# A change to a kernel

A Trainium2 kernel in raw Bass. Each change is traced through the code before it is run; then its result is given, and at the end why.

## The inputs

From the reference program:

~~~python
D_MODEL = 1024
BATCH = 1
SEQ = 512
DEPTH = 1
PLE_DIM = 256
D_MIX = D_MODEL
W_GRP = D_MIX // 4
N_HEADS_GRP = 4
HEAD_DIM = W_GRP // N_HEADS_GRP
GMLP_CHUNK = 128
RGLRU_CONV = 4
RGLRU_C = 8.0
HGRN_CHUNK = 64
POOL_WINDOWS = (2, 4, 8, 16)
D_FF = 2816
FFN_CONV = 3
EPS = 1e-6
COLS_A = 2 * W_GRP
COLS_B = 2 * W_GRP
COLS_C = 4 * W_GRP
COLS_D = W_GRP
OFF_B = COLS_A
OFF_C = OFF_B + COLS_B
OFF_D = OFF_C + COLS_C
D_PROJ = OFF_D + COLS_D
DEPTH_2 = 2
HEAD_DIM_2 = 64
ATTN_Q_HEADS = 8
ATTN_KV_HEADS = 2
ATTN_GROUP = ATTN_Q_HEADS // ATTN_KV_HEADS
ATTN_WIDTH = ATTN_Q_HEADS * HEAD_DIM_2
ATTN_KV_WIDTH = ATTN_KV_HEADS * HEAD_DIM_2
WINDOW = 128
ATTN_BLOCK = 128
RWKV_HEADS = 8
RWKV_WIDTH = RWKV_HEADS * HEAD_DIM_2
DECAY_LORA = 64
ICLR_LORA = 64
GATE_LORA = 128
RWKV_SIZES = (RWKV_WIDTH, RWKV_WIDTH, RWKV_WIDTH, DECAY_LORA, ICLR_LORA, GATE_LORA)
RWKV_COLS = sum(RWKV_SIZES)
RWKV_LN_EPS = 64e-5
RET_HEADS = 8
RET_WIDTH = RET_HEADS * HEAD_DIM_2
RET_CHUNK = 128
def setup_inputs(seed=0):
    out = dict(first_inputs(seed))
    for name, value in second_inputs(seed + 1).items():
        if name != "x":
            out[name + "_2"] = value
    return out
def setup_inputs(seed=0):
    import zlib
    import numpy as np
    out = dict(_drawn_inputs(seed))
    spreads = {}
    factors = {'a_ln_g': 8.0,
     'a_ln_b': 7.787,
     'b_ba': 8.0,
     'b_bx': 8.0,
     'c_norm_g': 5.286,
     'norm2_g': 2.71,
     'norm3_g': 26.327,
     'attn_q_norm_g_2': 8.0,
     'attn_k_norm_g_2': 8.0,
     'attn_sinks_2': 147.906,
     'rwkv_w2_2': 8.0,
     'rwkv_a0_2': 3.614,
     'rwkv_k_k_2': 7.183,
     'rwkv_k_a_2': 5.912,
     'rwkv_lnx_g_2': 6.065,
     'rwkv_lnx_b_2': 5.984,
     'norm2_g_2': 2.706}
    for name, (base, spread) in spreads.items():
        noise = np.random.default_rng([zlib.crc32(name.encode()), seed]).standard_normal(out[name].shape)
        drawn = base * np.exp(spread * noise) if base else spread * noise
        out[name] = jnp.asarray(drawn.astype(out[name].dtype))
    for name, factor in factors.items():
        out[name] = (out[name] * factor).astype(out[name].dtype)
    return out
~~~

## The kernel

This version passes the check below. Parts that the changes do not touch are left out, as marked.

~~~python
from contextlib import ExitStack
import numpy as np
import concourse.bass as bass
from concourse import mybir
F32, F32R, U32 = mybir.dt.float32, mybir.dt.float32r, mybir.dt.uint32
ACT, ALU = mybir.ActivationFunctionType, mybir.AluOpType
AX = mybir.AxisListType
P = 128
T = 512
NT = T // P
D = 1024
DC = D // P
LAYERS = 2
HD = 64
CH = 64
FFC = 2816 // P
# ... lines 17 to 23 left out
RW_PAIRS, RET_PAIRS, AT_PAIRS = 7, 8, 3
LAYER_PAIRS = RW_PAIRS + RET_PAIRS + AT_PAIRS + O_PAIRS + X_OUT + FFN_PAIRS
G_N1, G_N2, G_N3, G_FIN, G_L = 0, 1, 2, 3, 4
V_MU, V_W0, V_A0, V_KK, V_KA, V_RK, V_LNG, V_LNB, V_GQ, V_GK, V_SINK = 0, 14, 18, 22, 26, 30, 34, 38, 42, 43, 44
# ... lines 28 to 80 left out
def build(nc, dram, out):
    ctx = ExitStack()
    with ctx:
        at = [16512]
        def place(name, shape, dt=F32, offset=None):
            n = 4 * int(np.prod(shape))
            if offset is None:
                offset = at[0]
                at[0] += (n + 31) // 32 * 32
            return nc.alloc_sbuf_tensor_at(name, [P, *shape], dt, offset=offset), offset
        x, _ = place("x", (DC, T))
        xg_hi, _ = place("xg_hi", (DC, T), F32R)
        xg_lo, _ = place("xg_lo", (DC, T), F32R)
        junk, _ = place("junk", (1,))
        raw, _ = place("raw", (2, DC * P))
        w_hi, _ = place("w_hi", (2, DC * P), F32R)
        w_lo, _ = place("w_lo", (2, DC * P), F32R)
        rstd, _ = place("rstd", (T,))
        sumsq, sumsq_at = place("sumsq", (T,))
        K = {}
# ... lines 101 to 105 left out
        z, _ = place("z", (18, T))
        y_hi, _ = place("y_hi", (DC, T), F32R)
        y_lo, _ = place("y_lo", (DC, T), F32R)
# ... lines 109 to 115 left out
        att, _ = place("att", (2, 2, 4, P))
        sml, _ = place("sml", (64,))
# ... lines 118 to 127 left out
        z_rt, rt_at = place("z_rt", (16, T))
        scratch = at[0]
        C4 = 4 * 4 * T
        y1_hi, _ = place("y1_hi", (4, T), F32R, offset=rw_at)
        y1_lo, _ = place("y1_lo", (4, T), F32R, offset=rw_at + C4)
        z_at, _ = place("z_at", (6, T), offset=rw_at + 2 * C4)
        y2_hi, _ = place("y2_hi", (4, T), F32R, offset=rt_at)
        y2_lo, _ = place("y2_lo", (4, T), F32R, offset=rt_at + C4)
        hid_hi, _ = place("hid_hi", (DC, T), F32R, offset=rt_at)
        hid_lo, _ = place("hid_lo", (DC, T), F32R, offset=rt_at + 2 * C4)
        emb_at = base + 24 * 1024
        emb_hi, _ = place("emb_hi", (2, T), F32R, offset=emb_at)
        emb_lo, _ = place("emb_lo", (2, T), F32R, offset=emb_at + C4 // 2)
        emb, _ = place("emb", (2, T), F32, offset=emb_at + C4)
        assert emb_at + 3 * C4 // 2 <= rt_at and base + 4 * sum(int(np.prod(shape)) for _, shape in FIRST) <= emb_at
        rw = {}
        for name, shape in (("kk", (T,)), ("sq", (T,)), ("kp", (T,)), ("a", (T,)), ("Lr", (T,)), ("Dl", (T,)), ("eM", (T,)),
# ... lines 145 to 147 left out
            if name in ("X", "Y"):
                over = at[0]
                other, size = (("T", (NT, 2, HD)) if name == "X" else ("S", (2 * NT, HD)))
                rw[other], _ = place("rw_" + other, size, offset=over)
# ... lines 152 to 154 left out
        mixed, _ = place("mixed", (DC, T))
        ffn = {}
        for name in ("sq", "t", "act", "h"):
            ffn[name], h_at = place("ffn_" + name, (T,))
# ... lines 159 to 161 left out
        rstd_fin, sumsq_fin = z_rt[:, 15, :], z_rt[:, 14, :]
        at[0] = mixer
        rt = {}
        for name, shape in (("t1", (4, P)), ("t2", (4, P)), ("qr", (4, P)), ("kr", (4, P)), ("qx", (4, P)),
                            ("kz", (T,)), ("vt", (T,)), ("R", (4, P)), ("o", (4, P)), ("ST", (2, 4, P)), ("sq", (4, P)),
                            ("gs", (4, P))):
            rt[name], _ = place("rt_" + name, shape)
# ... lines 169 to 176 stand in the diff
        at[0] = max(end_rt, at[0])
        an["k"], _ = place("an_k", (2, P + T))
        assert at[0] <= 229376, at[0]
        at[0] = mixer
        an["rs"], _ = place("an_rs", (4, T))
        an["sq"], _ = place("an_sq", (5, T))
        assert at[0] <= end_rt, at[0]
        acc = [ctx.enter_context(nc.psum_tensor(f"acc{s}", [P, T], F32)) for s in range(2)]
        bank = [ctx.enter_context(nc.psum_tensor(f"bank{s}", [P, T], F32)) for s in range(6)]
# ... lines 186 to 200 left out
        pool_turn, act_turn, pe_turn, dve_turn = sem("pool_turn"), sem("act_turn"), sem("pe_turn"), sem("dve_turn")
        s1 = {n: sem("b1_" + n) for n in (
            "z", "vT", "iev", "act1", "vn", "wm", "sv", "conv", "ri", "sig", "la", "ea", "mlt", "scan", "hx", "hl", "lf", "lv",
            "ex", "qk", "sc", "scev", "free", "ed", "edx", "kh", "qe", "khT", "khv", "o", "kv", "st", "on", "os", "osq", "pool", "dwy", "sqr",
            "gel", "sil")}
        s2 = {n: sem("rw_" + n) for n in (
            "z", "lora_in", "wa", "sig", "kks", "L", "exp", "nrm_in", "nrm", "rn", "root", "kh", "ops", "tr", "tok",
# ... lines 208 to 216 stand in the diff
            return ap.unsqueeze(2).to_broadcast([ap.shape[0], ap.shape[1], n])
        def mid(ap, n):
            return ap.unsqueeze(1).to_broadcast([ap.shape[0], n, ap.shape[1]])
        def r3(ap, k):
            return ap.rearrange("p (a b) -> p a b", a=k)
        def bits(ap):
            return ap.bitcast(F32)
        def tile_of(t, a, k, n):
            return t[:, a:a + k, bass.ts(n, P)]
        block = ctx.enter_context(nc.Block())
        @block.sync
        def _(sp):
            def load(pairs, names, I0, index=None, from_pair=0):
                def one(i):
                    for s in range(2):
# ... lines 232 to 234 left out
                        sp.sem_inc(pe_turn, 1)
                        sp.dma_start(raw[:, s, 0:n], src[i + from_pair, s] if len(src.shape) == 4 else src[i + from_pair]).then_inc(raw_in[s], 16)
                with sp.Fori(0, pairs) as i:
# ... lines 238 to 255 left out
            with sp.Fori(0, LAYERS) as l:
                I = B1_PAIRS + l * LAYER_PAIRS
                sp.dma_start(K["vec2"][:], dram["vec2"][l]).then_inc(layer_in, 16)
# ... lines 259 to 262 left out
                sp.wait_ge(s2["done"], l * NT + NT)
                sp.sem_inc(pe_turn, 1)
# ... lines 265 to 276 left out
        def _(pool):
            for s in range(2):
                pool.sem_inc(w_split[s], 1)
            def split_pair(widths, I):
                for s in range(2):
# ... lines 282 to 285 left out
                    nc.gpsimd.tensor_scalar(w_hi[:, s, 0:n], raw[:, s, 0:n], 1.0, 0.0, ALU.mult, ALU.add).then_inc(w_half[s], 1)
# ... lines 287 to 372 left out
        def _(pe):
# ... lines 374 to 376 left out
            def mm(o, a, b, first, last, shared=False):
                return nc.tensor.matmul(o, a, b, start=first, stop=last, skip_group_check=shared)
            def slot(s, I, a, chunks, early=False):
                hi, lo = a
                if early:
                    pe.wait_ge(w_half[s], I + 1)
                else:
                    pe.wait_ge(w_split[s], I + 2)
                pe.wait_ge(acc_free[s], I + 1)
                pe.sem_inc(pe_turn, 1)
                n = len(chunks)
                for m, v in ((0, hi), (0, lo), (1, hi)):
                    w = (w_hi, w_lo)[m]
                    if early and m == 1:
                        pe.wait_ge(w_split[s], I + 2)
                        pe.sem_inc(pe_turn, 1)
                    for k, c in enumerate(chunks):
                        last = mm(acc[s][:], w[:, s, k * P:(k + 1) * P], v[:, c, :], v is hi and m == 0 and k == 0, m == 1 and k == n - 1)
                    if v is lo:
                        last.then_inc(hi_done[s], 1)
                last.then_inc(slot_done[s], 1)
            def late(s, I, a, chunks, ready, count, order=None):
                pe.wait_ge(w_split[s], I + 2)
                pe.wait_ge(acc_free[s], I + 1)
                pe.sem_inc(pe_turn, 1)
                n = len(chunks)
                for i, k in enumerate(order or range(n)):
                    w, c = slice(k * P, (k + 1) * P), chunks[k]
                    pe.wait_ge(ready, count + i + 1)
                    pe.sem_inc(pe_turn, 1)
# ... lines 407 to 448 left out
            xg, hid, yy, em = (xg_hi, xg_lo), (hid_hi, hid_lo), (y_hi, y_lo), (emb_hi, emb_lo)
            y1, y2, four = (y1_hi, y1_lo), (y2_hi, y2_lo), range(4)
            full = range(DC)
            def stats(count):
                pe.wait_ge(sumsq_ready, count)
                pe.sem_inc(pe_turn, 1)
# ... lines 455 to 464 left out
            def head_sums(o, v):
                return mm(o, K["headones"][:], v, True, True)
# ... lines 467 to 473 left out
            def transposed(b, src):
# ... lines 475 to 478 left out
                last.then_inc(s1["vT"], 1)
# ... lines 480 to 506 left out
            for lev in range(8):
                pe.wait_ge(s1["qk"], lev + 1)
                for half in range(2):
# ... lines 510 to 521 left out
                    last.then_inc(s1["sc"], 1)
# ... lines 523 to 534 left out
                            last = nc.tensor.transpose(o, z[:, 8 + j, n * P:(n + 1) * P], K["ident"][:])
                    last.then_inc(s1["khT"], 1)
                if lev == KV_LEV:
# ... lines 538 to 542 left out
                    last.then_inc(s1["kv"], 1)
            pe.wait_ge(s1["st"], NT - 1)
# ... lines 545 to 561 left out
            for j in range(2):
                pe.wait_ge(s1["osq"], j + 1)
                head_sums(bank[j][:], m1["ta"][:, j, :]).then_inc(s1["on"], 1)
# ... lines 565 to 575 left out
            with pe.Fori(0, LAYERS) as l:
                I = B1_PAIRS + l * LAYER_PAIRS
                def after(name, j, k, per):
                    pe.wait_ge(s2[name], l * 4 * per + j * per + k)
                    pe.sem_inc(pe_turn, 1)
                def part(s, I, lo, hi):
                    for k in range(lo, hi):
                        if k == 0:
                            pe.wait_ge(w_half[s], I + 1)
                            pe.sem_inc(pe_turn, 1)
                            pe.wait_ge(acc_free[s], I + 1)
                            pe.sem_inc(pe_turn, 1)
                        if k == 2 * DC:
                            pe.wait_ge(w_split[s], I + 2)
                            pe.sem_inc(pe_turn, 1)
# ... lines 591 to 605 left out
                def sums(j):
# ... lines 607 to 609 left out
                    head_sums(bank[1][:], rw["bon"][:]).then_inc(s2["nrm"], 1)
                def mean(j):
                    after("ysb", j, 1, 1)
                    head_sums(bank[2][:], z_rw[:, 4 + j, :]).then_inc(s2["ysum"], 1)
                def variance(j):
                    after("ysq", j, 1, 1)
                    head_sums(bank[3][:], rw["Lr"][:]).then_inc(s2["yvar"], 1)
                    mm(bank[4][:], K["g2"][:, j, :], z_rw[:, 13, :], True, True).then_inc(s2["gate"], 1)
                def rwkv_pair(j):
                    F = I + 2 * j
# ... lines 620 to 629 left out
                        nc.tensor.transpose(bank[0][:, n * P:(n + 1) * P], z_rw[:, 8 + j, n * P:(n + 1) * P], K["ident"][:])
# ... lines 631 to 639 left out
                    last.then_inc(s2["sc"], 1)
# ... lines 641 to 650 left out
                    last.then_inc(s2["sc"], 1)
# ... lines 652 to 751 left out
                pe.sem_inc(pe_turn, 1)
                pe.wait_ge(layer_in, load_wait * (1 + len(RWKV)) * (l + 1))
                pe.sem_inc(pe_turn, 1)
                lora(0)
                with pe.Fori(3, 5) as i:
                    for s in range(2):
                        slot(s, I + i, xg, full)
                sums(0)
                with pe.Fori(5, RW_PAIRS) as i:
                    for s in range(2):
                        slot(s, I + i, xg, full)
# ... lines 763 to 766 left out
                for i in range(AT_PAIRS):
                    slot(0, I + i, xg, full)
                    if i == 0:
                        mean(3)
                    if i > 0:
                        if i == 2:
                            after("done", 3, 1, 1)
                        pe.wait_ge(s4["sq"], AT_PAIRS * l + i)
                        pe.sem_inc(pe_turn, 1)
                        for c in range(2 * i - 2, 2 * i):
                            last = head_sums(bank[c][:], an["sq"][:, c, :])
                        last.then_inc(s4["ss"], 1)
                    slot(1, I + i, xg, full)
                    if i == 0:
                        variance(3)
                I = I + AT_PAIRS
                pe.wait_ge(s4["sq"], AT_PAIRS * l + AT_PAIRS)
                pe.sem_inc(pe_turn, 1)
                head_sums(bank[4][:], an["sq"][:, 4, :])
                for n in range(NT):
                    last = nc.tensor.transpose(bank[5][:, n * P:(n + 1) * P], z_at[:, 5, n * P:(n + 1) * P], K["ident"][:])
                last.then_inc(s4["ss"], 1)
                pe.wait_ge(s4["root"], AT_PAIRS * l + 2)
                pe.sem_inc(pe_turn, 1)
                pe.wait_ge(s2["done"], l * NT + NT)
# ... lines 792 to 824 stand in the diff
                    for h in range(8):
                        j, p = h // 2, h % 2
                        mm(bank[0][p * HD:(p + 1) * HD, j * P:(j + 1) * P], rt["vt"][:, h * HD:(h + 1) * HD],
                           rt["ST"][:, p, j, :], False, h == 7, True)
                    for j in range(4):
# ... lines 830 to 868 stand in the diff
                        for b in range(2):
# ... lines 870 to 875 stand in the diff
                with pe.Fori(0, DC) as j:
                    slot(0, I + j, xg, full)
                    slot(1, I + j, y1, four)
                I = I + DC
                hid0 = FFC + l * (DC + FFC)
# ... lines 881 to 883 left out
        def _(dve):
# ... lines 885 to 887 left out
            def tt(o, a, b, op=ALU.mult):
                return v.tensor_tensor(o, a, b, op)
            def done(s, I):
# ... lines 891 to 895 left out
            def gain_of(g, j):
                return K["gains"][:, g, bass.ds(j, 1)]
# ... lines 898 to 902 left out
            def add_to_x(I0, rounds=None, final=False):
                def low_half(j):
                    dve.wait_ge(hi_ready, rounds + j + 1)
                    tt(sumsq[:], sumsq[:], bank[2 + j % 2][:], ALU.add)
# ... lines 907 to 909 left out
                for j in range(DC):
                    done(j % 2, I0 + j // 2)
                    tt(x[:, j, :], x[:, j, :], acc[j % 2][:], ALU.add).then_inc(acc_free[j % 2], 1)
# ... lines 913 to 922 left out
            def scaled(s, I, dst):
                done(s, I)
                return tt(dst, acc[s][:], rstd[:])
            def hidden(j, gate, val, h=None):
                h = ffn["h"][:] if h is None else h
                tt(h, gate, val)
                dve.drain()
                splitted(hid_hi[:, j, :], hid_lo[:, j, :], h).then_inc(hid_ready, 1)
            def swiglu(I, pre0, rounds):
                for k, n in enumerate(PARTS):
                    with dve.Fori(0, n) as i:
# ... lines 934 to 936 left out
                        scaled(1, I + i, ffn["sq"][:]).then_inc(acc_free[1], 1)
                        dve.drain()
                        dve.wait_ge(h_act, pre0 + i + 1)
                        hidden(i, ffn["act"][:], ffn["sq"][:])
                    I, pre0 = I + n, pre0 + n
                    dve.drain()
                    last = k == len(PARTS) - 1
                    add_to_x(I, rounds if last else None, last); I = I + X_OUT
# ... lines 945 to 950 stand in the diff
            for c in range(DC):
                dve.wait_ge(x_in[c], load_wait)
                v.tensor_scalar(ffn["t"][:], x[:, c, :], K["gains"][:, G_N1, c:c + 1], None, ALU.mult)
                dve.drain()
                splitted(xg_hi[:, c, :], xg_lo[:, c, :], ffn["t"][:]).then_inc(xg_ready, 1)
                dve.wait_ge(squared, c + 1)
                tt(sumsq[:], sumsq[:], mixed[:, c, :], ALU.add)
# ... lines 958 to 962 left out
            def take(i, dst):
                for s in range(2):
                    scaled(s, i, dst[:, s, :]).then_inc(acc_free[s], 1)
# ... lines 966 to 976 left out
            for j in range(2):
                v.tensor_scalar(m1["ta"][:, j, :], m1["td"][:, j, 16:16 + T], col(U_CW + 4 * j + 3), col(U_CB + j), ALU.mult, ALU.add)
            dve.drain()
            for k in range(3):
                for j in range(2):
                    v.scalar_tensor_tensor(m1["ta"][:, j, :], m1["td"][:, j, 13 + k:13 + k + T], col(U_CW + 4 * j + k),
                                           m1["ta"][:, j, :], ALU.mult, ALU.add)
# ... lines 984 to 993 left out
            tt(K["ws"][:], K["ws"][:], mid(K["causal"][:], 4)).then_inc(s1["wm"], 1)
# ... lines 995 to 1023 left out
            st = sml[:, 24:48].rearrange("p (n c) -> p n c", n=NT)
# ... lines 1025 to 1095 left out
            def chosen(lev):
                for half in range(2):
                    dve.wait_ge(s1["sc"], 2 * lev + half + 1)
# ... lines 1099 to 1102 left out
            def added(tiles):
                if 0 in tiles:
                    dve.wait_ge(s1["kv"], 1)
                    ms(z[:, 8:10, :])
                    dve.drain()
                for n in tiles:
# ... lines 1109 to 1118 left out
                    dve.sem_inc(s1["st"], 1)
# ... lines 1120 to 1122 left out
            for lev in range(7):
# ... lines 1124 to 1126 left out
                if lev == 1:
                    dve.wait_ge(s1["vT"], 2)
# ... lines 1129 to 1245 left out
            vec2 = K["vec2"]
            def pcol(k, n=4):
                return vec2[:, k:k + n]
            with dve.Fori(0, LAYERS) as l:
# ... lines 1250 to 1268 left out
                def after(name, j, k, per):
                    dve.wait_ge(s2[name], l * 4 * per + j * per + k)
                def say(name, k=1):
                    dve.drain()
                    dve.sem_inc(s2[name], k)
                def in_chunks(ap):
                    return ap.rearrange("p (i t) -> p i t", t=CH)
                kk, sq, kp, ra, Lr, Dl, eM, bon = (rw[k][:] for k in ("kk", "sq", "kp", "a", "Lr", "Dl", "eM", "bon"))
# ... lines 1277 to 1317 left out
                def rwkv_pair(j):
                    F = I + 2 * j
                    def take(s, k):
                        scaled(s, F + k, z_rt[:, 4 * j + 2 * k + s, :]).then_inc(acc_free[s], 1)
# ... lines 1322 to 1425 left out
                def normalise_queries(i):
                    dve.wait_ge(s4["root"], AT_PAIRS * l + i + 1)
                    for c in (2 * i, 2 * i + 1):
                        v.scalar_tensor_tensor(z_at[:, c, :], z_at[:, c, :], pcol(V_GQ, 1), an["rs"][:, c, :], ALU.mult, ALU.mult)
                for i in range(AT_PAIRS):
                    for s in range(2):
                        scaled(s, I + i, z_at[:, 2 * i + s, :]).then_inc(acc_free[s], 1)
# ... lines 1433 to 1435 left out
                    for c in (2 * i, 2 * i + 1):
                        if c < 5:
                            tt(an["sq"][:, c, :], z_at[:, c, :], z_at[:, c, :])
                    dve.drain()
                    dve.sem_inc(s4["sq"], 1)
                    if i > 0:
                        normalise_queries(i - 1)
                I = I + AT_PAIRS
                def gate(i, first):
                    scaled(0, first + i, ffn["t"][:]).then_inc(acc_free[0], 1)
                    dve.drain()
                    dve.sem_inc(o_gate, 1)
                def branch(i, first, dst):
                    dve.wait_ge(o_sig, l * O_PAIRS + i + 1)
                    done(1, first + i)
                    tt(dst, acc[1][:], ffn["act"][:]).then_inc(acc_free[1], 1)
                    dve.drain()
                O = I
                dve.wait_ge(retat_in, load_wait * len(RETAT) * (l + 1))
# ... lines 1455 to 1535 stand in the diff
                        dve.drain()
                        v.tensor_reduce(an["mx"][:, hs], an["s"][:, p], AX.X, ALU.max)
                        dve.drain()
                        tt(an["mx"][:, hs], an["mx"][:, hs], pcol(V_SINK + 4 * p, 4), ALU.max)
# ... lines 1540 to 1564 stand in the diff
                    tt(ffn["h"][:], ffn["h"][:], mixed[:, j, :], ALU.add)
                    dve.drain()
                    splitted(hid_hi[:, j, :], hid_lo[:, j, :], ffn["h"][:]).then_inc(hid_ready, 1)
                I = I + O_PAIRS
                dve.drain()
# ... lines 1570 to 1576 left out
        def _(act):
            def fn(o, i, f, **kw):
                return nc.scalar.activation(o, i, f, **kw)
            def rsqrt(o, sums, n, eps=None):
                if eps is None:
                    fn(o, sums, ACT.Ln)
                else:
                    fn(o, sums, ACT.Ln, scale=1.0 / n, bias=K["eps"][:, eps:eps + 1])
                act.drain()
                return fn(o, o, ACT.Exp, scale=-0.5)
# ... lines 1587 to 1591 left out
            def roots(count, load=True):
# ... lines 1593 to 1595 left out
                act.sem_inc(act_turn, 1)
                rsqrt(rstd[:], bank[5][:], D, 0).then_inc(root_ready, 1)
            def high_halves(added, gain):
                table(LOG_EXP)
                for j in range(DC):
                    act.wait_ge(x_ready, added + j + 1)
                    act.sem_inc(act_turn, 1)
# ... lines 1603 to 1606 left out
            def gates(n, pre0, f, name, src="t"):
                table(name)
                with act.Fori(0, n) as i:
                    act.wait_ge(h_pre, pre0 + i + 1)
                    act.sem_inc(act_turn, 1)
# ... lines 1612 to 1618 left out
            rsqrt(rstd[:], bank[5][:], D, 0).then_inc(root_ready, 1)
# ... lines 1620 to 1635 left out
            act.wait_ge(s1["vT"], 1)
# ... lines 1637 to 1653 left out
            rsqrt(sml[:, 0:4], ag[:, :, 1], 1, 0).then_inc(s1["sqr"], 1)
# ... lines 1655 to 1668 left out
            for lev in range(7):
# ... lines 1670 to 1672 left out
                if lev == 0:
                    act.wait_ge(s1["vT"], 2)
# ... lines 1675 to 1727 left out
            with act.Fori(0, LAYERS) as l:
# ... lines 1729 to 1731 left out
                act.sem_inc(act_turn, 1)
                fn(z_rw[0:HD, 12, :], z_rw[0:HD, 12, :], ACT.Tanh)
                fn(z_rw[:, 13, :], z_rw[:, 13, :], ACT.Sigmoid).then_inc(s2["lora_in"], 1)
                vec2 = K["vec2"]
                def after(name, j, k, per):
                    act.wait_ge(s2[name], l * 4 * per + j * per + k)
                    act.sem_inc(act_turn, 1)
# ... lines 1739 to 1744 left out
                def keys(j):
                    fn(rw["kk"][:], z_rw[:, 4 + j, :], ACT.Identity, scale=vcol(V_KK + j))
                    fn(rw["sq"][:], z_rw[:, 4 + j, :], ACT.Square, scale=vcol(V_KK + j)).then_inc(s2["kks"], 1)
# ... lines 1748 to 1753 left out
                def spread(j):
# ... lines 1755 to 1757 left out
                    rsqrt(rw["Lr"][:], bank[3][:], HD, 1).then_inc(s2["yroot"], 1)
                def rwkv_pair(j):
# ... lines 1760 to 1768 left out
                    rsqrt(rw["sq"][:], rw["sq"][:], 1).then_inc(s2["root"], 1)
# ... lines 1770 to 1773 left out
                    fn(rw["tokK"][:].rearrange("p n e -> p (n e)"), bank[5][:], ACT.Copy).then_inc(s2["tok"], 1)
# ... lines 1775 to 1779 left out
                    for lev in range(1, 6):
                        for p in range(2):
# ... lines 1782 to 1785 left out
                            fn(rw["G"][:, p].rearrange("p n t -> p (n t)"), bank[3 + p][:, 0:T // 2], ACT.Copy).then_inc(s2["gev"], 1)
                        if lev == 1:
                            after("w", j, 1, 1)
                            fn(rw["AW"][:].rearrange("p n h s e -> p (n h) s e")[:, :, 1, :], r3(bank[5][:], 8), ACT.Copy).then_inc(s2["wev"], 1)
# ... lines 1790 to 1795 left out
                    fn(rw["AU"][:, 0].rearrange("p n s t -> p (n s t)"), bank[0][:], ACT.Copy).then_inc(s2["auev"], 1)
                    after("tq", j, 1, 1)
                    for c in range(2):
                        last = fn(rw["T"][:, :, c, :], r3(bank[c][:], NT)[:, :, HD:P], ACT.Copy)
# ... lines 1800 to 1803 left out
                act.sem_inc(act_turn, 1)
# ... lines 1805 to 1811 left out
                def gate_sigmoid(i):
                    act.wait_ge(o_gate, l * O_PAIRS + i + 1)
                    act.sem_inc(act_turn, 1)
                    fn(ffn["act"][:], ffn["t"][:], ACT.Sigmoid).then_inc(o_sig, 1)
                def root_of(count, pairs):
                    act.wait_ge(s4["ss"], AT_PAIRS * l + count)
                    act.sem_inc(act_turn, 1)
# ... lines 1819 to 1823 left out
                    return last
                for i in range(2):
                    root_of(i + 1, [(an["rs"][:, c, :], c) for c in (2 * i, 2 * i + 1)]).then_inc(s4["root"], 1)
                root_of(3, [(an["k"][:, 0, P:], 4)])
                fn(z_at[:, 5, :], bank[5][:], ACT.Copy).then_inc(s4["root"], 1)
# ... lines 1829 to 1868 stand in the diff
                            fn(s1h, s1h, ACT.Exp, bias=an["nm"][:, h:h + 1], accum_out=an["sum"][:, h:h + 1])
                        act.drain()
                        act.sem_inc(s4["p"], 1)
                    table(SIGMOID)
# ... lines 1873 to 1879 stand in the diff
                    table(EXP_TANH)
                table(SIGMOID)
                with act.Fori(0, DC) as i:
                    gate_sigmoid(2 * DC + i)
                high_halves(3 * DC + 2 * DC * l, G_L + 1 + 2 * l)
# ... lines 1885 to 1897 left out
def block_diagonal(w):
    o = np.zeros((P, 2, P), w.dtype)
    for h in range(4):
        p = slice((h % 2) * HD, (h % 2 + 1) * HD)
        o[p, h // 2, p] = w[h]
    return o
def lay_out(a):
# ... lines 1905 to 1915 left out
    both = [c for j in range(FFC) for c in (j, FFC + j)]
# ... lines 1917 to 1938 left out
    for l in range(LAYERS):
# ... lines 1940 to 1950 left out
        gate, up = slots(w["w_ffn_gate"]).reshape(FFC, P, DC * P), slots(w["w_ffn_up"]).reshape(FFC, P, DC * P)
# ... lines 1952 to 1979 left out
~~~

## The check

Each version is built for the chip and then run in the instruction-level simulator with its race detector on. The run must end, and the outputs must be finite and agree with the reference within bounds. A version can fail by a data race, a semaphore race, a deadlock, NaN or inf, wrong values, a read of memory that it has not written, or a refusal by the build. The simulator fills memory that was never written with NaN and refuses most reads of bytes that still belong to an earlier tile.

## Change 1, to the kernel above

~~~diff
--- before.py
+++ after.py
@@ -169,8 +169,6 @@
         end_rt = at[0]
         at[0] = mixer
         an = {}
-        an["q"], _ = place("an_q", (4, P), offset=h_at)
-        an["kw"], _ = place("an_kw", (2, 2 * P), offset=sumsq_at)
         for name, shape in (("v", (2, P)), ("s", (2, 4, 2 * P)), ("pT", (8, 2, P)), ("o", (4, P)), ("mx", (8,)),
                             ("nm", (8,)), ("sum", (8,)), ("es", (8,))):
             an[name], _ = place("an_" + name, shape)
@@ -208,9 +206,9 @@
             "sc", "scev", "g1", "tl", "y", "yi", "g", "xt", "gev", "w", "wev", "au", "auev", "tq", "tev", "qev", "dd", "y0", "st",
             "yo", "ysb", "ysum", "yc", "ysq", "yvar", "yroot", "gate", "done")}
         s3 = {n: sem("rt_" + n) for n in (
-            "z", "sw", "vf", "vT", "rot", "sc", "st", "ktr", "kz", "vt", "o", "rev", "osb", "osum", "root", "silu", "done")}
+            "z", "sw", "vT", "rot", "sc", "st", "ktr", "kz", "vt", "o", "rev", "osb", "osum", "root", "silu", "done")}
         s4 = {n: sem("an_" + n) for n in (
-            "sq", "ss", "root", "kn", "qc", "sc", "mx", "p", "pn", "pT", "pTe", "o", "done")}
+            "sq", "ss", "root", "kn", "kc", "sc", "mx", "p", "pn", "pT", "pTe", "o", "done")}
         o_gate, o_sig = sem("o_gate"), sem("o_sig")
         load_wait = 16
         def bc(ap, n):
@@ -792,33 +790,47 @@
                 pe.sem_inc(pe_turn, 1)
                 pe.wait_ge(retat_in, load_wait * len(RETAT) * (l + 1))
                 pe.sem_inc(pe_turn, 1)
-                with pe.Fori(0, NT) as n:
-                    it, F = l * NT + n, I + 2 * n
-                    def after(name, k, per=1):
-                        pe.wait_ge(s3[name], it * per + k)
-                        pe.sem_inc(pe_turn, 1)
-                    pe.wait_ge(s3["z"], l + 1)
-                    after("rev", 1, 2)
+                O = I
+                def after(sems, name, n, k=1, per=1):
+                    pe.wait_ge(sems[name], (l * NT + n) * per + k)
+                    pe.sem_inc(pe_turn, 1)
+                def rotate(n):
+                    after(s3, "rev", n)
                     mm(bank[0][:], K["swap"][:], tile_of(z_rt, 0, 4, n), True, True)
                     mm(bank[1][:], K["swap"][:], tile_of(z_rt, 4, 4, n), True, True).then_inc(s3["sw"], 1)
-                    after("vf", 1)
-                    pe.wait_ge(s4["root"], AT_PAIRS * l + AT_PAIRS)
-                    pe.sem_inc(pe_turn, 1)
+                    if n == 0:
+                        pe.wait_ge(s4["root"], AT_PAIRS * l + AT_PAIRS)
+                        pe.sem_inc(pe_turn, 1)
                     for j in range(4):
-                        last = nc.tensor.transpose(bank[5][:, j * P:(j + 1) * P], rt["o"][:, j, :], K["ident"][:])
+                        last = nc.tensor.transpose(bank[5][:, j * P:(j + 1) * P], z_rt[:, 12 + j, n * P:(n + 1) * P], K["ident"][:])
                     last.then_inc(s3["vT"], 1)
+                def attend(n):
+                    after(s4, "kc", n)
+                    for j in range(4):
+                        for p in range(2):
+                            r = slice(p * HD, (p + 1) * HD)
+                            last = mm(bank[2 * p + j // 2][:, (j % 2) * 2 * P:(j % 2 + 1) * 2 * P], z_at[r, j, n * P:(n + 1) * P],
+                                      an["k"][r, j // 2, n * P:(n + 2) * P], True, True)
+                    last.then_inc(s4["sc"], 1)
+                pe.wait_ge(s3["z"], l + 1)
+                pe.sem_inc(pe_turn, 1)
+                rotate(0)
+                for n in range(NT):
+                    F = O + 2 * n
                     slot(0, F, xg, full)
-                    after("rot", 1)
-                    for p in range(2):
-                        r = slice(p * HD, (p + 1) * HD)
-                        for j in range(4):
+                    after(s3, "rot", n)
+                    for j in range(4):
+                        for p in range(2):
+                            r = slice(p * HD, (p + 1) * HD)
                             mm(bank[2 + p][:, j * P:(j + 1) * P], rt["kr"][r, j, :], rt["qr"][r, j, :], True, True)
+                    if n > 0:
+                        after(s3, "root", n - 1)
                     for j in range(4):
                         last = nc.tensor.transpose(bank[4][:, j * P:(j + 1) * P], rt["kr"][:, j, :], K["ident"][:])
                     last.then_inc(s3["sc"], 1)
                     slot(1, F, y1, four)
-                    after("kz", 1)
-                    after("vt", 1)
+                    after(s3, "kz", n)
+                    after(s3, "vt", n)
                     for j in range(4):
                         js = slice(j * P, (j + 1) * P)
                         mm(bank[0][:, js], rt["R"][:, j, :], rt["qx"][:, j, :], j == 0, False, True)
@@ -830,39 +842,33 @@
                         js = slice(j * P, (j + 1) * P)
                         last = mm(bank[1][:, js], rt["kz"][:, js], rt["vt"][:, js], True, True)
                     last.then_inc(s3["o"], 1)
-                    after("osb", 1)
-                    head_sums(bank[5][:], rt["sq"][:].rearrange("p a b -> p (a b)")).then_inc(s3["osum"], 1)
                     slot(0, F + 1, xg, full)
+                    after(s3, "osb", n)
+                    head_sums(bank[4][:], rt["sq"][:].rearrange("p a b -> p (a b)")).then_inc(s3["osum"], 1)
+                    if n < NT - 1:
+                        rotate(n + 1)
+                    else:
+                        after(s3, "rev", NT)
+                        attend(0)
                     slot(1, F + 1, y1, four)
-                I = I + 2 * NT
-                pe.wait_ge(s3["rev"], 2 * (l * NT + NT))
-                pe.sem_inc(pe_turn, 1)
-                with pe.Fori(0, NT) as n:
-                    it, F = l * NT + n, I + 2 * n
-                    def after(name, k, per=1):
-                        pe.wait_ge(s4[name], it * per + k)
+                I = O + 2 * NT
+                for n in range(NT):
+                    F = I + 2 * n
+                    slot(0, F, xg, full)
+                    if n == 0:
+                        pe.wait_ge(s3["done"], l * NT + NT)
                         pe.sem_inc(pe_turn, 1)
-                    after("qc", 1)
-                    for p in range(2):
-                        r = slice(p * HD, (p + 1) * HD)
-                        for j in range(4):
-                            last = mm(bank[2 * p + j // 2][:, (j % 2) * 2 * P:(j % 2 + 1) * 2 * P], an["q"][r, j, :],
-                                      an["kw"][r, j // 2, :], True, True)
-                        last.then_inc(s4["sc"], 1)
-                    slot(0, F, xg, full)
-                    pe.wait_ge(s3["done"], l * NT + NT)
-                    pe.sem_inc(pe_turn, 1)
                     slot(1, F, y2, four)
                     slot(0, F + 1, xg, full)
                     for p in range(2):
-                        after("pn", p + 1, 2)
+                        after(s4, "pn", n, p + 1, 2)
                         for j in range(4):
                             for b in range(2):
                                 last = nc.tensor.transpose(bank[2 * p + j // 2][:, (2 * (j % 2) + b) * P:(2 * (j % 2) + b + 1) * P],
                                                            an["s"][:, p, j, b * P:(b + 1) * P], K["ident"][:])
                         last.then_inc(s4["pT"], 1)
                     slot(1, F + 1, y2, four)
-                    after("pTe", 1)
+                    after(s4, "pTe", n)
                     for h in range(8):
                         j, p = h // 2, h % 2
                         kv = h // 4
@@ -870,6 +876,8 @@
                             last = mm(bank[4][p * HD:(p + 1) * HD, j * P:(j + 1) * P], an["v"][:, b, kv * HD:(kv + 1) * HD],
                                       an["pT"][:, 4 * p + j, b, :], b == 0, b == 1)
                     last.then_inc(s4["o"], 1)
+                    if n < NT - 1:
+                        attend(n + 1)
                 I = I + 2 * NT
                 pe.wait_ge(s4["done"], l * NT + NT)
                 pe.sem_inc(pe_turn, 1)
@@ -945,6 +953,7 @@
                 return I
             def ms(ap, val=0.0):
                 return v.memset(ap, val)
+            dve.sem_inc(s3["rev"], 1)
             ms(sumsq[:])
             dve.wait_ge(keep_in, load_wait * (len(KEEP) - 1))
             dve.drain()
@@ -1455,81 +1464,79 @@
                 ms(rt["R"][:])
                 dve.drain()
                 dve.sem_inc(s3["z"], 1)
-                with dve.Fori(0, NT) as n:
-                    it = l * NT + n
-                    def after(name, k, per=1):
-                        dve.wait_ge(s3[name], it * per + k)
-                    def say(name, k=1):
-                        dve.drain()
-                        dve.sem_inc(s3[name], k)
-                    say("rev")
-                    cosn, sinn = (mid(K[k][:, bass.ts(n, P)], 4) for k in ("cos", "sin"))
-                    for a, dst in ((0, "qr"), (4, "kr")):
-                        tt(rt["t1"][:], tile_of(z_rt, a, 4, n), cosn)
-                        if a == 0:
-                            after("sw", 1)
-                        tt(rt["t2"][:], r3(bank[a // 4][:], 4), sinn)
-                        dve.drain()
-                        tt(rt[dst][:], rt["t1"][:], rt["t2"][:], ALU.add)
-                        dve.drain()
+                def after(sems, name, n, k=1, per=1):
+                    dve.wait_ge(sems[name], (l * NT + n) * per + k)
+                def say(sems, name):
+                    dve.drain()
+                    dve.sem_inc(sems[name], 1)
+                def rotated(n):
+                    ns = slice(n * P, (n + 1) * P)
+                    cosn, sinn = mid(K["cos"][:, ns], 4), mid(K["sin"][:, ns], 4)
+                    tt(rt["t1"][:], tile_of(z_rt, 0, 4, n), cosn)
+                    after(s3, "sw", n)
+                    tt(rt["t2"][:], r3(bank[0][:], 4), sinn)
+                    dve.drain()
+                    tt(rt["qr"][:], rt["t1"][:], rt["t2"][:], ALU.add)
+                    dve.drain()
+                    tt(rt["t1"][:], tile_of(z_rt, 4, 4, n), cosn)
+                    tt(rt["t2"][:], r3(bank[1][:], 4), sinn)
                     tt(rt["qx"][:], rt["qr"][:], K["xi"][:])
-                    say("rot")
+                    dve.drain()
+                    tt(rt["kr"][:], rt["t1"][:], rt["t2"][:], ALU.add)
+                    say(s3, "rot")
+                rotated(0)
+                for n in range(NT):
                     gate(2 * n, O)
-                    after("sc", 1)
+                    after(s3, "sc", n)
                     for p in range(2):
                         tt(rt["ST"][:, p], r3(bank[2 + p][:], 4), K["dmat"][:, p])
                     tt(r3(rt["kz"][:], 8), r3(bank[4][:], 8), bc(K["zeta"][:], HD))
-                    say("kz")
+                    say(s3, "kz")
                     dve.wait_ge(s4["root"], AT_PAIRS * l + AT_PAIRS)
                     for kv in (1, 0):
-                        r, at_n = slice(kv * HD, (kv + 1) * HD), bass.ds(n * P + P, P)
-                        v.scalar_tensor_tensor(an["k"][r, kv, at_n], z_at[r, 4, bass.ts(n, P)], vec2[r, V_GK:V_GK + 1],
+                        r, at_n = slice(kv * HD, (kv + 1) * HD), slice(n * P + P, n * P + 2 * P)
+                        v.scalar_tensor_tensor(an["k"][r, kv, at_n], z_at[r, 4, n * P:(n + 1) * P], vec2[r, V_GK:V_GK + 1],
                                                an["k"][r, 0, at_n], ALU.mult, ALU.mult)
                     dve.drain()
                     dve.sem_inc(s4["kn"], 1)
                     branch(2 * n, O, mixed[:, 2 * n, :])
-                    after("o", 1)
+                    after(s3, "o", n)
                     v.tensor_copy(rt["o"][:], r3(bank[0][:], 4))
+                    tt(rt["R"][:], rt["R"][:], bc(K["cdecay"][:], P))
                     dve.drain()
                     tt(rt["sq"][:], rt["o"][:], rt["o"][:])
-                    say("osb")
-                    tt(rt["R"][:], rt["R"][:], bc(K["cdecay"][:], P))
-                    dve.drain()
+                    say(s3, "osb")
                     for p in range(2):
                         r = slice(p * HD, (p + 1) * HD)
                         tt(rt["R"][r, :, r], rt["R"][r, :, r], r3(bank[1][r, :], 4)[:, :, r], ALU.add)
-                    say("rev")
-                    after("root", 1)
+                    say(s3, "rev")
+                    gate(2 * n + 1, O)
+                    if n < NT - 1:
+                        rotated(n + 1)
+                    after(s3, "root", n)
                     tt(rt["o"][:], rt["o"][:], rt["sq"][:])
                     dve.drain()
-                    after("silu", 1)
+                    after(s3, "silu", n)
                     tt(rt["o"][:], rt["o"][:], rt["gs"][:])
                     dve.drain()
-                    gate(2 * n + 1, O)
                     splitted(tile_of(y2_hi, 0, 4, n), tile_of(y2_lo, 0, 4, n), rt["o"][:])
                     branch(2 * n + 1, O, mixed[:, 2 * n + 1, :])
-                    say("done")
+                    say(s3, "done")
                 ms(an["v"][:])
                 dve.drain()
-                with dve.Fori(0, NT) as n:
-                    it = l * NT + n
-                    def after(name, k, per=1):
-                        dve.wait_ge(s4[name], it * per + k)
+                for n in range(NT):
                     def add_branch(k):
                         j = 2 * n + k
                         branch(DC + j, O, ffn["sq"][:])
                         tt(mixed[:, j, :], mixed[:, j, :], ffn["sq"][:], ALU.add)
                         dve.drain()
-                    def say(name, k=1):
-                        dve.drain()
-                        dve.sem_inc(s4[name], k)
                     v.tensor_copy(an["v"][:, 0, :], an["v"][:, 1, :])
                     dve.drain()
-                    v.tensor_copy(an["v"][:, 1, :], z_at[:, 5, bass.ts(n, P)])
+                    v.tensor_copy(an["v"][:, 1, :], z_at[:, 5, n * P:(n + 1) * P])
                     mask = K["atmask"][:, n, :]
+                    after(s4, "sc", n)
                     for p in range(2):
                         hs = slice(4 * p, 4 * p + 4)
-                        after("sc", p + 1, 2)
                         for b in range(2):
                             v.scalar_tensor_tensor(an["s"][:, p, 2 * b:2 * b + 2, :], r3(bank[2 * p + b][:], 2), HD ** -0.5, mid(mask, 2),
                                                    ALU.mult, ALU.add)
@@ -1540,25 +1547,25 @@
                         dve.drain()
                         v.tensor_scalar(an["nm"][:, hs], an["mx"][:, hs], -1.0, None, ALU.mult)
                         tt(an["es"][:, hs], pcol(V_SINK + 4 * p, 4), an["mx"][:, hs], ALU.subtract)
-                        say("mx")
+                        say(s4, "mx")
                     gate(DC + 2 * n, O)
                     for p in range(2):
                         hs = slice(4 * p, 4 * p + 4)
-                        after("p", p + 1, 2)
+                        after(s4, "p", n, p + 1, 2)
                         tt(an["sum"][:, hs], an["sum"][:, hs], an["es"][:, hs], ALU.add)
                         dve.drain()
                         v.reciprocal(an["sum"][:, hs], an["sum"][:, hs])
                         dve.drain()
                         tt(an["s"][:, p], an["s"][:, p], bc(an["sum"][:, hs], 2 * P))
-                        say("pn")
+                        say(s4, "pn")
                     add_branch(0)
                     gate(DC + 2 * n + 1, O)
                     add_branch(1)
-                    after("o", 1)
+                    after(s4, "o", n)
                     v.tensor_copy(an["o"][:], r3(bank[4][:], 4))
                     dve.drain()
                     splitted(tile_of(y1_hi, 0, 4, n), tile_of(y1_lo, 0, 4, n), an["o"][:])
-                    say("done")
+                    say(s4, "done")
                 with dve.Fori(0, DC) as j:
                     gate(2 * DC + j, O)
                     branch(2 * DC + j, O, ffn["h"][:])
@@ -1829,40 +1836,33 @@
                 table(SILU)
                 act.wait_ge(s3["z"], l + 1)
                 act.sem_inc(act_turn, 1)
-                with act.Fori(0, NT) as n:
-                    it = l * NT + n
-                    def after(name, k, per=1):
-                        act.wait_ge(s3[name], it * per + k)
-                        act.sem_inc(act_turn, 1)
-                    after("rev", 1, 2)
-                    fn(rt["o"][:], tile_of(z_rt, 12, 4, n), ACT.Copy).then_inc(s3["vf"], 1)
+                def after(sems, name, n, k=1, per=1):
+                    act.wait_ge(sems[name], (l * NT + n) * per + k)
+                    act.sem_inc(act_turn, 1)
+                for n in range(NT):
+                    if n > 0:
+                        after(s3, "done", n - 1)
                     fn(rt["gs"][:], tile_of(z_rt, 8, 4, n), ACT.Silu).then_inc(s3["silu"], 1)
                     table(SIGMOID)
-                    after("vT", 1)
+                    after(s3, "vT", n)
                     fn(rt["vt"][:], bank[5][:], ACT.Copy).then_inc(s3["vt"], 1)
                     gate_sigmoid(2 * n)
                     table(LOG_EXP)
-                    after("osum", 1)
-                    rsqrt(rt["sq"][:], r3(bank[5][:], 4), HD, 0).then_inc(s3["root"], 1)
+                    after(s3, "osum", n)
+                    rsqrt(rt["sq"][:], r3(bank[4][:], 4), HD, 0).then_inc(s3["root"], 1)
                     table(SIGMOID)
-                    act.wait_ge(s4["kn"], it + 1)
-                    act.sem_inc(act_turn, 1)
+                    after(s4, "kn", n)
                     for kv in range(2):
-                        r, q, at_n = slice(kv * HD, (kv + 1) * HD), slice((1 - kv) * HD, (2 - kv) * HD), bass.ds(n * P + P, P)
-                        fn(an["k"][q, kv, at_n], an["k"][r, kv, at_n], ACT.Copy)
+                        r, q, at_n = slice(kv * HD, (kv + 1) * HD), slice((1 - kv) * HD, (2 - kv) * HD), slice(n * P + P, n * P + 2 * P)
+                        last = fn(an["k"][q, kv, at_n], an["k"][r, kv, at_n], ACT.Copy)
+                    last.then_inc(s4["kc"], 1)
                     gate_sigmoid(2 * n + 1)
                     table(SILU)
                 table(EXP_TANH)
                 act.drain()
-                with act.Fori(0, NT) as n:
-                    it = l * NT + n
-                    def after(name, k, per=1):
-                        act.wait_ge(s4[name], it * per + k)
-                        act.sem_inc(act_turn, 1)
-                    fn(an["kw"][:], an["k"][:, :, bass.ds(n * P, 2 * P)], ACT.Copy)
-                    fn(an["q"][:], tile_of(z_at, 0, 4, n), ACT.Copy).then_inc(s4["qc"], 1)
+                for n in range(NT):
                     for p in range(2):
-                        after("mx", p + 1, 2)
+                        after(s4, "mx", n, p + 1, 2)
                         fn(an["es"][:, 4 * p:4 * p + 4], an["es"][:, 4 * p:4 * p + 4], ACT.Exp)
                         for h in range(4 * p, 4 * p + 4):
                             s1h = an["s"][:, p, h % 4, :]
@@ -1873,7 +1873,7 @@
                     gate_sigmoid(DC + 2 * n)
                     gate_sigmoid(DC + 2 * n + 1)
                     for p in range(2):
-                        after("pT", p + 1, 2)
+                        after(s4, "pT", n, p + 1, 2)
                         for b in (2 * p, 2 * p + 1):
                             last = fn(an["pT"][:, 2 * b:2 * b + 2].rearrange("p a b c -> p (a b c)"), bank[b][:], ACT.Copy)
                     last.then_inc(s4["pTe"], 1)
~~~

### Trace

1. Hunks in order.
- `an["q"]` (at `h_at`) and `an["kw"]` (at `sumsq_at`) go.
- `s3["vf"]` goes; `s4["qc"]` becomes `s4["kc"]`.
- PE: `Fori` loops become Python loops. `rotate(n)` (banks 0, 1, 5) and `attend(n)` (banks 0-3) run a tile ahead, and `osum` moves from bank 5 to bank 4.
- DVE: one early `rev` increment, `rotated(n)` ahead, the `R` decay moved before `osb`, and `gate(2n+1)` moved up.
- ACT: the copies into `rt["o"]`, `an["kw"]` and `an["q"]` go; `kc` and a wait on `done` are added.

2. Are the counts of `rev` right? The old code said it twice a tile. Now `dve.sem_inc(s3["rev"], 1)` runs once, then `say(s3, "rev")` once a tile. PE waits `(l*NT+n)+1`. Layer 0: `rotate(0)` waits 1, met by the early increment; `rotate(1)` waits 2, after tile 0; `rotate(3)` waits 4; `after(s3, "rev", NT)` waits 5, after tile 3. Layer 1: `rotate(0)` waits 5, already reached, then 6, 7, 8, 9. Every increment comes from the DVE queue in order, so no two sources compete. In layer 1 `rotate(0)` relies on the waits ahead of it: root at `AT_PAIRS * l + 2` covers ACT's reads of banks 0 and 1, and `s3["z"]` covers the `z_rt` rows.

3. The other counts. `sc` was raised twice a tile and is now raised once by `attend`; DVE waits once with per=1. `kc` is raised once a tile, on the second key copy, and waited once. `pn`, `pT`, `mx` and `p` keep per=2 and are raised twice. `z` is raised once a layer. No printed wait on `vf` or `qc` remains.

4. Can the new order lock? Tile 0.
- PE: `rotate(0)`, slot 0, `rot`, `sc`, slot 1, `kz` and `vt`, `o`, slot 0, `osb`, `osum`, `rotate(1)`, slot 1.
- DVE: `gate(0)`, `sc`, `kz`, `kn`, `branch(0)`, `o`, `osb`, `rev`, `gate(1)`, `rotated(1)`, `root`, `silu`, `branch(1)`, `done`.
- ACT: `silu`, `vT`, `vt`, sigmoid 0, `osum`, `root`, `kn`, `kc`, sigmoid 1, then `done` of tile 0.

`rotated(1)` needs `sw` 2, which needs `rev` 2, said earlier on DVE. PE's slot 0 before `osb` needs `acc_free[0]` from `gate(0)`. PE's slot 1 needs `acc_free[1]` from `branch(0)`, already issued ahead of `osb`. ACT's wait on `done` needs `branch(1)`, which needs sigmoid 1, ahead of that wait. In tile 1, `vt` waits on ACT passing `done` of tile 0, and PE has by then issued the slot that `branch(1)` reads. On the last tile `attend(0)` needs `kc` 1, long raised. Every edge points backwards, so no cycle forms.

5. The attention handoff: PE takes slot 0, then waits on `s3["done"]` NT, whose `branch(7)` reads the slot issued before. DVE's first `sc` was raised by `attend(0)`. `attend(1)` follows `o` of tile 0 and waits `kc`, complete by then. This closes as well.

6. Banks 0 and 1. `rotate(n+1)` overwrites them after `rev`, which drains behind `v.tensor_copy(rt["o"][:], r3(bank[0][:], 4))` and the add from `bank[1]`. `rotated(n+1)` reads them behind `sw`, and PE's next write there is behind `kz` of n+1, later on DVE. For `attend(0)`, `after(s3, "rev", NT)` covers banks 0 and 1, and the `kz` wait covers DVE's reads of banks 2 and 3.

7. Bank 5. `rotate(n+1)` transposes into it while ACT might still read tile n's v. PE has already passed `after(s3, "vt", n)`. For tile 0 the guarded root wait covers the `z_at[:, 5, :]` copy.

8. Bank 4 now carries three things. The transposes of tile n precede `kz`; `head_sums(bank[4][:]...)` follows PE's wait on `kz`. Its reader is the Ln inside `rsqrt`, with a drain before the Exp that raises `root`. The next tile's transposes are behind `after(s3, "root", n - 1)`. After tile 3 the next writer is attention's `o`, behind `s3["done"]` NT, which DVE raises after waiting on the last `root`. Closed.

9. Banks 0-3 in attention: `attend(n+1)` follows PE's wait on `pTe` n, so ACT's copies out are finished, and DVE's score reads precede `pn`. The j-outer, p-inner order puts different row tiles side by side. The Trainium skill's PSUM page warns that different row tiles may not write one bank at once. In `attend`, p=0 writes banks 0 and 1 and p=1 writes banks 2 and 3; in `sc`, p picks `bank[2 + p]`. Within one `sc` group or one `attend` the row tiles never share a bank.

10. SBUF ahead of time. `rotated(n+1)` overwrites `qr`, `kr` and `qx` before tile n is fully done. Their PE readers end with `o` of tile n, which DVE has waited on. `t1` is rewritten for the keys only after the drain behind the `qr` add. The decay of `R` also sits after that `o` wait, and `say(s3, "osb")` drains before the adds into `R`. ACT's write of `vt` for n+1 is behind `vT` of n+1, later on PE than the `o` that reads the old one. `gs` waits on `done` of n-1, after DVE's multiply.

11. `y2_hi` and `y2_lo` lie on `z_rt` rows 0-7. DVE writes tile n there while rotation is one tile ahead. `rotate(n+1)` and `rotated(n+1)` read columns of tile n+1 only, and tile n's readers ended before. The v transposes read rows 12-15, outside `y2`. Disjoint.

12. `gate(2n+1)` now runs before normalisation. It overwrites `ffn["t"]` after `branch(2n)` waited on `o_sig`, so ACT has read it; ACT's new `ffn["act"]` follows `branch(2n)`'s drain. No overlap.

13. Operands of `attend`: does PE read final data directly? `z_at` rows 0-3 are normalised on DVE, drained before `kn`. ACT waits `kn`, and `kc` rides its second copy; the PSUM page calls ACT's queue strict FIFO. Tile n reads columns nP to (n+2)P: for 0, 0-255; for 3, 384-639 of 640. Key blocks n-1 and n are covered by `kc` n. While `attend(0)` reads 0-255, tile 3's copies write 512-639. Columns 0-127 are the same bytes the removed `kw` copy read; their initialisation is in lines left out. Both operands are F32 in SBUF at the same start partition, 0 or 64; each output is 256 columns inside one bank.

14. Aliases at `mixer`. `an["sq"]` spans 8-18 KiB, over `qx`, `kz`, `vt`, `R` and `o`; `vt` is written after `vT`, behind PE's reads. `ms(rt["R"][:])` follows DVE's wait on root 2, so row 3 has been read. `an["s"]` and `an["pT"]` land on retention buffers only after the scores and the transposes, by which time retention's readers are behind. The removed tiles had explicit offsets, so nothing else moves.

15. Rebinding `after` and `say`: in the printed lines the RWKV callers with the old signature are traced before the new definitions.

16. Weighing: no fault found. The riskiest new access is the rewrite of bank 4 by the next tile's transposes against ACT's Ln, closed by `after(s3, "root", n - 1)`; next is PE's direct read of `an["k"]`, closed by `kc`. The left-out lines leave a small remainder. The forecast is a pass.

Verdict before the run: it passes the check (chance of passing: 86 in 100).

### Result

The version passed the check.

## Why change 1 passed

A near version failed with a data race:

~~~text
PsumBankConflict: PSUM bank conflict (core 0): PE WRITE(bank4) and the earlier Activation READ(bank4) both use PSUM bank 6, partitions 0-31, and nothing orders them: the earlier instruction is Activation instruction #321 and engine PE is only synchronized with Activation instructions through #320.
Prior Instruction I-12747 : ACT Activation out=[dt.float32@rt_sq_155_set:[[512, 128], [1, 512]]] in=[dt.float32@bank4_set:[[512, 128], [1, 512]], dt.float32@eps_61_set:[[2, 128], [1, 1]], 0.015625, 0] func=ActivationFunctionType.Ln 
[cut]
~~~

From that version to this one:

~~~diff
--- before.py
+++ after.py
@@ -824,4 +824,6 @@
                             r = slice(p * HD, (p + 1) * HD)
                             mm(bank[2 + p][:, j * P:(j + 1) * P], rt["kr"][r, j, :], rt["qr"][r, j, :], True, True)
+                    if n > 0:
+                        after(s3, "root", n - 1)
                     for j in range(4):
                         last = nc.tensor.transpose(bank[4][:, j * P:(j + 1) * P], rt["kr"][:, j, :], K["ident"][:])
~~~

The easiest place to break was PSUM bank 4. The change moves `head_sums(bank[4][:], ...)` there from bank 5, and ACT reads it in `rsqrt(rt["sq"][:], r3(bank[4][:], 4), HD, 0)`. The next tile's key transposes overwrite the same bank. `rotated(n + 1)` now runs on DVE before `after(s3, "root", n)`, so `rot` of tile n+1 says nothing about that read.

The line that holds it is `after(s3, "root", n - 1)`, just before the transposes. `root` is raised by the Exp, behind the Ln and a drain, so the bank has been read.

The near version lacks only that wait. Its message names the earlier ACT Ln reading `bank4` and a PE write to it. The PE instruction is cut off; it is likely the next tile's key transpose, directly behind the added wait. PE was ordered only through ACT #320, and the Ln is #321.

In the kernel before the change `osum` lay in bank 5, and the next `bank[5]` transposes waited on `vf`, raised by ACT after `root` on its own queue. The rule comes from the message and the PSUM page of the Trainium skill: two engines may not touch one bank and quadrant unordered.

The trace in hindsight. The forecast was right. Step 8 decided it: it found the Ln as bank 4's reader, placed the next tile's transposes behind `after(s3, "root", n - 1)`, and followed the bank on to attention's `o`. Step 16 named that same rewrite as the riskiest access, and the near version's message reports a race on that bank with that same Ln. Step 13 left the initialisation of `an["k"]` columns 0-127 to unprinted lines; the pass settles that doubt for the simulator. The row-tile point of step 9 rests on the printed bank indices; a chip run is not run.

To carry over. When a software-pipelining change moves a PSUM result to another bank, find that result's last reader on another engine and check that the next writer's wait comes after it. A wait that used to imply the read may stop doing so once its producer is issued a tile earlier.
